# A change to a kernel

A Trainium2 kernel in Tile. Each change is traced through the code before it is run; then its result is given, and at the end why.

## The reference

~~~python
import math
import jax, jax.numpy as jnp
from jax import lax
import numpy as np
D_MODEL = 2048
BATCH = 1
SEQ = 512
DEPTH = 2
N_A_LAYERS = DEPTH // 2
N_B_LAYERS = DEPTH - N_A_LAYERS
S5_WIDTH = D_MODEL
S5_GROUP = 16
S5_GROUPS = S5_WIDTH // S5_GROUP
S5_STATE = 64
DT_MIN = 1e-3
DT_MAX = 1e-1
FOX_HEAD_DIM = 128
FOX_HEADS = D_MODEL // FOX_HEAD_DIM
FOX_WIDTH = FOX_HEADS * FOX_HEAD_DIM
Q_BLOCK = 128
RMS_EPS = 1e-6
NEG_INF = -1e30
kernel_name = "yoco_s5_fox_hybrid"
F32 = jnp.float32
def rmsnorm(x, g):
    xf = x.astype(F32)
    y = xf * lax.rsqrt(jnp.mean(xf * xf, axis=-1, keepdims=True) + RMS_EPS)
    return (y * g.astype(F32)).astype(x.dtype)
def s5_ssm(u, a_re, a_im, log_dt, b_re, b_im, c_re, c_im, d_skip):
    bsz, seq, _ = u.shape
    uf = u.astype(F32).reshape(bsz, seq, S5_GROUPS, S5_GROUP)
    dt = jnp.exp(log_dt.astype(F32))[:, None]
    ar = a_re.astype(F32)
    ai = a_im.astype(F32)
    mag = jnp.exp(ar * dt)
    abar_re = mag * jnp.cos(ai * dt)
    abar_im = mag * jnp.sin(ai * dt)
    den = ar * ar + ai * ai
    nr = abar_re - 1.0
    coef_re = (nr * ar + abar_im * ai) / den
    coef_im = (abar_im * ar - nr * ai) / den
    bu_re = jnp.einsum('bsgc,gpc->bsgp', uf, b_re.astype(F32))
    bu_im = jnp.einsum('bsgc,gpc->bsgp', uf, b_im.astype(F32))
    x_re = coef_re * bu_re - coef_im * bu_im
    x_im = coef_re * bu_im + coef_im * bu_re
    shape_a = (1, seq, S5_GROUPS, S5_STATE)
    a_seq_re = jnp.broadcast_to(abar_re, shape_a)
    a_seq_im = jnp.broadcast_to(abar_im, shape_a)
    def combine(left, right):
        a1r, a1i, b1r, b1i = left
        a2r, a2i, b2r, b2i = right
        return (a2r * a1r - a2i * a1i,
                a2r * a1i + a2i * a1r,
                a2r * b1r - a2i * b1i + b2r,
                a2r * b1i + a2i * b1r + b2i)
    _, _, h_re, h_im = lax.associative_scan(combine, (a_seq_re, a_seq_im, x_re, x_im), axis=1)
    y = (jnp.einsum('bsgp,gcp->bsgc', h_re, c_re.astype(F32))
         - jnp.einsum('bsgp,gcp->bsgc', h_im, c_im.astype(F32)))
    y = y + d_skip.astype(F32).reshape(S5_GROUPS, S5_GROUP) * uf
    return y.reshape(bsz, seq, S5_WIDTH)
def s5_layer(h, g_pre, g_post, w_in, a_re, a_im, log_dt, b_re, b_im, c_re, c_im, d_skip, w_glu, b_glu, w_out):
    xn = rmsnorm(h, g_pre)
    uz = xn @ w_in
    u, z = jnp.split(uz, 2, axis=-1)
    y = s5_ssm(u, a_re, a_im, log_dt, b_re, b_im, c_re, c_im, d_skip)
    y = jax.nn.gelu(y)
    y = y * jax.nn.sigmoid(y @ w_glu.astype(F32) + b_glu.astype(F32))
    y = y.astype(h.dtype) * jax.nn.silu(z)
    return h + rmsnorm(y @ w_out, g_post)
def shared_kv(h, g_kv, w_kv, b_f):
    bsz, seq, _ = h.shape
    kvf = rmsnorm(h, g_kv) @ w_kv
    k = kvf[..., :FOX_WIDTH]
    v = kvf[..., FOX_WIDTH:2 * FOX_WIDTH]
    f_logit = kvf[..., 2 * FOX_WIDTH:]
    k = k.reshape(bsz, seq, FOX_HEADS, FOX_HEAD_DIM).transpose(0, 2, 1, 3)
    v = v.reshape(bsz, seq, FOX_HEADS, FOX_HEAD_DIM).transpose(0, 2, 1, 3)
    log_f = jax.nn.log_sigmoid(f_logit.astype(F32) + b_f.astype(F32))
    cum = jnp.cumsum(log_f, axis=1).transpose(0, 2, 1)
    return k, v, cum
def fox_attention(q, k, v, cum):
    bsz, nh, seq, dh = q.shape
    nblk = seq // Q_BLOCK
    qb = q.reshape(bsz, nh, nblk, Q_BLOCK, dh).transpose(2, 0, 1, 3, 4)
    cb = cum.reshape(bsz, nh, nblk, Q_BLOCK).transpose(2, 0, 1, 3)
    kpos = jnp.arange(seq)
    scale = dh ** -0.5
    def block(args):
        q_i, c_i, i = args
        s = jnp.einsum('bhqd,bhkd->bhqk', q_i, k, preferred_element_type=F32) * scale
        s = s + c_i[..., :, None] - cum[:, :, None, :]
        qpos = i * Q_BLOCK + jnp.arange(Q_BLOCK)
        s = jnp.where(kpos[None, :] <= qpos[:, None], s, NEG_INF)
        p = jax.nn.softmax(s, axis=-1)
        return jnp.einsum('bhqk,bhkd->bhqd', p.astype(v.dtype), v)
    o = lax.map(block, (qb, cb, jnp.arange(nblk)))
    return o.transpose(1, 2, 0, 3, 4).reshape(bsz, nh, seq, dh)
def fox_layer(h, g_pre, g_post, w_in, w_out, k, v, cum):
    bsz, seq, _ = h.shape
    qz = rmsnorm(h, g_pre) @ w_in
    q, z = jnp.split(qz, 2, axis=-1)
    q = q.reshape(bsz, seq, FOX_HEADS, FOX_HEAD_DIM).transpose(0, 2, 1, 3)
    o = fox_attention(q, k, v, cum)
    o = o.transpose(0, 2, 1, 3).reshape(bsz, seq, FOX_WIDTH)
    o = o.astype(h.dtype) * jax.nn.silu(z)
    return h + rmsnorm(o @ w_out, g_post)
def setup_inputs(seed: int = 0) -> dict:
    key = jax.random.key(seed)
    ks = jax.random.split(key, 24)
    nrm = lambda k, shp, s: jax.random.normal(k, shp, F32) * s
    n = jnp.arange(S5_STATE, dtype=F32)
    a_re = -0.5 + nrm(ks[4], (N_A_LAYERS, S5_GROUPS, S5_STATE), 0.01)
    a_im = math.pi * n + nrm(ks[5], (N_A_LAYERS, S5_GROUPS, S5_STATE), 0.01)
    log_dt = jax.random.uniform(ks[6], (N_A_LAYERS, S5_GROUPS), F32, math.log(DT_MIN), math.log(DT_MAX))
    return {
        "x": nrm(ks[0], (BATCH, SEQ, D_MODEL), 1.0),
        "norm_pre": 1.0 + nrm(ks[1], (DEPTH, D_MODEL), 0.02),
        "norm_post": 1.0 + nrm(ks[2], (DEPTH, D_MODEL), 0.02),
        "s5_w_in": nrm(ks[3], (N_A_LAYERS, D_MODEL, 2 * S5_WIDTH), D_MODEL ** -0.5),
        "s5_a_re": a_re,
        "s5_a_im": a_im,
        "s5_log_dt": log_dt,
        "s5_b_re": nrm(ks[7], (N_A_LAYERS, S5_GROUPS, S5_STATE, S5_GROUP), (2 * S5_GROUP) ** -0.5),
        "s5_b_im": nrm(ks[8], (N_A_LAYERS, S5_GROUPS, S5_STATE, S5_GROUP), (2 * S5_GROUP) ** -0.5),
        "s5_c_re": nrm(ks[9], (N_A_LAYERS, S5_GROUPS, S5_GROUP, S5_STATE), S5_STATE ** -0.5),
        "s5_c_im": nrm(ks[10], (N_A_LAYERS, S5_GROUPS, S5_GROUP, S5_STATE), S5_STATE ** -0.5),
        "s5_d": nrm(ks[11], (N_A_LAYERS, S5_WIDTH), 1.0),
        "s5_w_glu": nrm(ks[12], (N_A_LAYERS, S5_WIDTH, S5_WIDTH), S5_WIDTH ** -0.5),
        "s5_b_glu": nrm(ks[13], (N_A_LAYERS, S5_WIDTH), 0.01),
        "s5_w_out": nrm(ks[14], (N_A_LAYERS, S5_WIDTH, D_MODEL), S5_WIDTH ** -0.5),
        "kv_norm": 1.0 + nrm(ks[15], (D_MODEL,), 0.02),
        "kv_w": nrm(ks[16], (D_MODEL, 2 * FOX_WIDTH + FOX_HEADS), D_MODEL ** -0.5),
        "kv_b_f": jax.random.uniform(ks[17], (FOX_HEADS,), F32, 2.0, 7.0),
        "fox_w_in": nrm(ks[18], (N_B_LAYERS, D_MODEL, 2 * FOX_WIDTH), D_MODEL ** -0.5),
        "fox_w_out": nrm(ks[19], (N_B_LAYERS, FOX_WIDTH, D_MODEL), FOX_WIDTH ** -0.5),
    }
def reference(x, norm_pre, norm_post, s5_w_in, s5_a_re, s5_a_im, s5_log_dt, s5_b_re, s5_b_im,
              s5_c_re, s5_c_im, s5_d, s5_w_glu, s5_b_glu, s5_w_out, kv_norm, kv_w, kv_b_f,
              fox_w_in, fox_w_out):
    h = x
    k = v = cum = None
    for layer in range(DEPTH):
        if layer < N_A_LAYERS:
            i = layer
            h = s5_layer(h, norm_pre[layer], norm_post[layer], s5_w_in[i], s5_a_re[i], s5_a_im[i],
                         s5_log_dt[i], s5_b_re[i], s5_b_im[i], s5_c_re[i], s5_c_im[i], s5_d[i],
                         s5_w_glu[i], s5_b_glu[i], s5_w_out[i])
        else:
            if layer == N_A_LAYERS:
                k, v, cum = shared_kv(h, kv_norm, kv_w, kv_b_f)
            j = layer - N_A_LAYERS
            h = fox_layer(h, norm_pre[layer], norm_post[layer], fox_w_in[j], fox_w_out[j], k, v, cum)
    return h
_drawn_inputs = setup_inputs
def setup_inputs(seed=0):
    import zlib
    import numpy as np
    out = dict(_drawn_inputs(seed))
    spreads = {}
    factors = {'s5_a_re': 8.0, 's5_b_glu': 8.0, 'kv_norm': 3.721}
    for name, (base, spread) in spreads.items():
        noise = np.random.default_rng([zlib.crc32(name.encode()), seed]).standard_normal(out[name].shape)
        drawn = base * np.exp(spread * noise) if base else spread * noise
        out[name] = __import__('jax').numpy.asarray(drawn.astype(out[name].dtype))
    for name, factor in factors.items():
        out[name] = (out[name] * factor).astype(out[name].dtype)
    return out
~~~

## The kernel

This version passes the check below. Parts that the changes do not touch are left out, as marked.

~~~python
import math
from contextlib import ExitStack
import numpy as np
import concourse.bass as bass
import concourse.bacc as bacc
import concourse.tile as tile
from concourse import mybir
from concourse.bass_utils import run_bass_kernel_spmd
F32 = mybir.dt.float32
F32R = mybir.dt.float32r
I32 = mybir.dt.int32
AF = mybir.ActivationFunctionType
ALU = mybir.AluOpType
AX = mybir.AxisListType
PSUM = bass.MemoryType.PSUM
DRAM = bass.MemoryType.DRAM
P = 128
S = 512
NQ = 4
CL = 8
NC = S // CL
EPS = 1e-6
MAGIC = 12582912.0
GELU_C = math.sqrt(2.0 / math.pi)
def _series(f, lo, hi, n):
    t = np.cos((2 * np.arange(400) + 1) * np.pi / 800)
    z = 0.5 * (hi - lo) * t + 0.5 * (hi + lo)
    a = np.stack([z ** (i + 1) for i in range(n)], 1)
    sc = np.abs(a).max(0)
    c = np.linalg.lstsq(a / sc, f(z) - 1.0, rcond=None)[0] / sc
    return [float(v) for v in c]
def _f_exp(z):
    return np.exp(z)
def _f_sin(z):
    r = np.sqrt(np.maximum(z, 1e-30))
    return np.sin(r) / r
def _f_cos(z):
    return np.cos(np.sqrt(np.maximum(z, 0)))
def _f_atanh(z):
    r = np.sqrt(np.maximum(z, 1e-30))
    return np.arctanh(r) / r
EXP_C = [1.0, 0.5, 1.0 / 6, 1.0 / 24, 1.0 / 120, 1.0 / 720, 1.0 / 5040]
SIN_C = _series(_f_sin, 0.0, (math.pi / 2) ** 2 * 1.01, 6)
COS_C = _series(_f_cos, 0.0, (math.pi / 2) ** 2 * 1.01, 6)
ATH_C = _series(_f_atanh, 0.0, 1.0 / 9, 7)
# ... lines 46 to 50 left out
class Kern:
    def __init__(self, tc, ctx, D):
        self.tc, self.ctx, self.nc = tc, ctx, tc.nc
        self.D, self.K, self.wb = D, D // P, 2
    def tt(self, out, a, b, op):
        self.nc.vector.tensor_tensor(out, a, b, op=op)
    def stt(self, out, a, s, b, op0, op1):
        self.nc.vector.scalar_tensor_tensor(out, a, s, b, op0=op0, op1=op1)
    def ts(self, out, a, s1, op0, s2=None, op1=None):
        if op1 is None:
            self.nc.vector.tensor_scalar(out, a, s1, None, op0=op0)
        else:
            self.nc.vector.tensor_scalar(out, a, s1, s2, op0=op0, op1=op1)
    def act(self, out, in_, f=AF.Copy, **kw):
        self.nc.scalar.activation(out, in_, f, **kw)
    def horner(self, q, z, cs):
        self.ts(q, z, cs[-1], ALU.mult)
        for c in reversed(cs[:-1]):
            self.stt(q, q, c, z, ALU.add, ALU.mult)
    def exp_acc(self, out, x, t, n, r, q):
        self.ts(x, x, -87.0, ALU.max, 88.0, ALU.min)
        self.ts(t, x, 1.0 / math.log(2.0), ALU.mult, MAGIC, ALU.add)
        self.ts(n, t, MAGIC, ALU.subtract)
        self.stt(r, n, -LN2_HI, x, ALU.mult, ALU.add)
        self.stt(r, n, -LN2_LO, r, ALU.mult, ALU.add)
        self.ts(t, t, 127.0, ALU.add)
        self.ts(n.bitcast(I32), t.bitcast(I32), 23, ALU.logical_shift_left)
        self.horner(q, r, EXP_C)
        self.stt(out, q, 1.0, n, ALU.add, ALU.mult)
# ... lines 80 to 93 left out
    def cmul(self, o_re, o_im, a_re, a_im, b_re, b_im, t1, t2, eng=None):
        e = eng or self.nc.vector
        e.tensor_tensor(t1, a_re, b_re, op=ALU.mult)
        e.tensor_tensor(t2, a_im, b_im, op=ALU.mult)
        e.tensor_tensor(o_re, t1, t2, op=ALU.subtract)
        e.tensor_tensor(t1, a_re, b_im, op=ALU.mult)
        e.tensor_tensor(t2, a_im, b_re, op=ALU.mult)
        e.tensor_tensor(o_im, t1, t2, op=ALU.add)
    def csq_unit(self, o_re, o_im, a_re, a_im, t):
        self.stt(o_im, a_re, 2.0, a_im, ALU.mult, ALU.mult)
        self.stt(t, a_im, -2.0, a_im, ALU.mult, ALU.mult)
        self.ts(o_re, t, 1.0, ALU.add)
    def bank(self, tag="b", name="bank"):
        return self.pp.tile([P, S], F32, tag=tag, name=name, bufs=(3 if tag == "proj" else 5))
    def piece(self, src, scale=None, pool=None, urgent=True, eng=None):
# ... lines 109 to 111 left out
        with self.tc.high_priority() if urgent else ExitStack():
            raw = self.wp.tile(shp, F32, tag="wraw", name="wraw", bufs=4)
# ... lines 114 to 116 left out
            hi = wp.tile(shp, F32R, tag=f"whi{n}", name="whi", bufs=2)
            lo = wp.tile(shp, F32R, tag=f"wlo{n}", name="wlo", bufs=2)
# ... lines 119 to 121 left out
    def stream(self, items, urgent=True):
        self.items, self.ready = list(items), []
        self.ahead(urgent)
    def ahead(self, urgent=True):
        if self.items and len(self.ready) < 1:
            key, w, scale, *eng = self.items.pop(0)
            hk = (8 * P + 64) // w.shape[-1]
            hk = max(n for n in range(1, min(hk, self.K) + 1) if self.K % n == 0)
            pcs = [self.piece(w[:, k:k + hk, :], None if scale is None else scale[:, k:k + hk], None, urgent, *eng)
                   for k in range(0, self.K, hk)]
            self.ready.append((key, pcs))
    def mm3(self, ps, hi, lo, xh, xl, k):
        mm = self.nc.tensor.matmul
        mm(ps, lhsT=hi, rhs=xh, start=(k == 0), stop=False)
        mm(ps, lhsT=lo, rhs=xh, start=False, stop=False)
        mm(ps, lhsT=hi, rhs=xl, start=False, stop=(k == self.K - 1))
    def proj(self, key, xh, xl, parts=None):
        nc, K = self.nc, self.K
# ... lines 140 to 143 left out
        for t0, t1, before in parts or [(0, S, None)]:
# ... lines 145 to 153 left out
        nc, K = self.nc, self.K
# ... lines 155 to 168 left out
    def tok_stage(self, w, g, xh, xl, slot, done, then=None):
        nc, K, D = self.nc, self.K, self.D
        nb = S // P
        gb = self.tp.tile([P, D], F32, tag="gb", name="gb")
        nc.sync.dma_start(gb, bass.AP(g.tensor, g.offset, [[0, P], [1, D]]))
        W = min(S, D)
        nch = D // W
        parts = [(c, 0, W) for c in range(nch - 1)] + [(nch - 1, 0, W // 2), (nch - 1, W // 2, W // 2)]
        ss = [self.cp.tile([P, 1, len(parts)], F32, tag=f"ss{b}", name="ss", bufs=2) for b in range(nb)]
# ... lines 178 to 181 left out
        def mm(ps, b, k, hi, lo):
            bs = slice(b * P, (b + 1) * P)
            nc.tensor.matmul(ps, lhsT=xh[k][:, bs], rhs=hi, start=(k == 0), stop=False)
            nc.tensor.matmul(ps, lhsT=xh[k][:, bs], rhs=lo, start=False, stop=False)
            nc.tensor.matmul(ps, lhsT=xl[k][:, bs], rhs=hi, start=False, stop=(k == K - 1))
        def evac(n, b, ps):
            c, f0, fw = parts[n]
            o = og[c, b][:, f0:f0 + fw]
            junk = self.tp.tile([P, fw], F32, tag="junk", name="junk", bufs=2)
            self.act(junk, ps, AF.Square, accum_out=ss[b][:, 0, n:n + 1])
            self.tt(o, ps, gb[:, c * W + f0:c * W + f0 + fw], ALU.mult)
# ... lines 193 to 218 left out
    def resid(self, b, c, out, o, r, x, last=(3,)):
        if c % 2 if b < S // P - 1 else c in last:
            self.act(o, o, AF.Copy, scale=r)
            self.nc.gpsimd.tensor_tensor(out, o, x, op=ALU.add)
        else:
            self.stt(out, o, r, x, ALU.mult, ALU.add)
    def split(self, src, hi, lo):
        self.act(hi, src)
        self.tt(lo, src, hi, ALU.subtract)
    def rsqrt(self, ss, scale, out_scale=1.0):
        nb = ss.shape[1]
        m = self.cp.tile([P, 4, nb], F32, tag=f"rs_m{nb}", name="rs_m", bufs=2)
# ... lines 231 to 248 left out
    def rows(self, r, out, pool, tag):
        nc = self.nc
        nb = S // P
        rb = pool.tile([P, nb, P], F32, tag=tag, name="rs_b", bufs=2 if tag == "ev" else 1)
        nc.vector.tensor_copy(rb, r.unsqueeze(2).to_broadcast([P, nb, P]))
        ps = self.bank(name="rows")
        for b in range(nb):
            nc.tensor.matmul(ps[:, b * P:(b + 1) * P], lhsT=rb[:, b, :], rhs=self.ident, start=True, stop=True)
        self.act(out, ps)
    def ssm_params(self, i):
        nc, NG = self.nc, self.NG
        sp = self.sp
        A, E, R, CO = self.AP, self.E, self.R, self.CO
        s1 = sp.tile([P, 16, NG], F32, tag="Bt", name="scr1")
        s2 = sp.tile([P, 17, NG], F32, tag="tmp", name="scr2")
        s3 = sp.tile([P, 15, NG], F32, tag="BT", name="scr3")
# ... lines 265 to 293 left out
        def pw(o, a, b, n_=1):
            bb = [A[:, c, :, b:b + 1] for c in (0, 1)]
            if n_ > 1:
                bb = [v.to_broadcast([P, NG, n_]) for v in bb]
            self.cmul(A[:, 0, :, o:o + n_], A[:, 1, :, o:o + n_], A[:, 0, :, a:a + n_], A[:, 1, :, a:a + n_],
                      bb[0], bb[1], w1[:, :, :n_], w2[:, :, :n_])
# ... lines 300 to 313 left out
                  for x in (2, 8))
        e = lambda b: (c[:, :, :, b], si[:, :, :, b])
        self.csq_unit(*e(2), *e(1), g)
        self.csq_unit(*e(4), *e(2), g)
        self.cmul(*e(3), *e(1), *e(2), w3[:, :, :, 0], w4[:, :, :, 0])
        b4 = [v.unsqueeze(3).to_broadcast([P, NG, 2, 3]) for v in e(4)]
        self.cmul(*e(slice(5, 8)), *e(slice(1, 4)), *b4, w3, w4)
        self.ts(E[:, :, 1, 0], E[:, :, 1, 2], -1.0, ALU.mult)
    def ssm_group(self, i, q0, nq):
        nc, sp = self.nc, self.sp
        bc = [P, nq, 32]
        B4 = self.B4 = sp.tile([P, nq, 3, 16], F32, tag="B4", name="B4")
        Ca = sp.tile([P, nq, 16, 2], F32, tag="Ca", name="Ca")
        Cb = sp.tile([P, nq, 16, 2], F32, tag="Cb", name="Cb")
        self.C4 = [v.rearrange("p q c s -> p q (c s)") for v in (Ca, Cb)]
        braw = sp.tile([P, nq, 3, 16], F32, tag="braw", name="braw")
        nc.sync.dma_start(braw[:, :, 1:3], i["ssm_b"][:, q0:q0 + nq])
        nc.sync.dma_start(Ca, i["ssm_c"][:, q0:q0 + nq])
        self.act(braw[:, :, 0], braw[:, :, 2], scale=-1.0)
        co = lambda c: self.CO[:, c, q0:q0 + nq].unsqueeze(2).to_broadcast(bc)
        two = lambda v, s: v[:, :, s:s + 2].rearrange("p q s c -> p q (s c)")
        t = sp.tile(bc, F32, tag="tmp", name="gt")
        self.tt(two(B4, 1), two(braw, 1), co(0), ALU.mult)
        self.tt(t, two(braw, 0), co(1), ALU.mult)
        self.tt(two(B4, 1), two(B4, 1), t, ALU.add)
        self.act(B4[:, :, 0], B4[:, :, 2], scale=-1.0)
        self.act(Cb, Ca[:, :, :, ::-1], scale=-1.0)
        self.act(Ca[:, :, :, 1], Ca[:, :, :, 1], scale=-1.0)
    def ssm_tables(self, i, j):
        nc, sp = self.nc, self.sp
        if j % 4 == 0:
            self.ssm_group(i, NQ * j, min(4 * NQ, self.NG - NQ * j))
        ql = NQ * (j % 4)
        qs = slice(NQ * j, NQ * j + NQ)
        T = {}
        rot = T["rot"] = sp.tile([P, NQ, 3, NC], F32, tag="rot", name="rot")
        rv = rot[:, :, 1:3].rearrange("p q s (a b) -> p q (s a) b", b=8)
        bc = [P, NQ, 16, 8]
        e8 = lambda s: self.E[:, qs, 1, s:s + 2].rearrange("p q s a -> p q (s a)").unsqueeze(3).to_broadcast(bc)
        e1 = lambda s: self.E[:, qs, 0, 1 + s].unsqueeze(2).to_broadcast(bc)
        t = sp.tile(bc, F32, tag="tmp", name="rt")
        self.tt(rv, e8(1), e1(0), ALU.mult)
        self.tt(t, e8(0), e1(1), ALU.mult)
        self.tt(rv, rv, t, ALU.add)
        self.act(rot[:, :, 0], rot[:, :, 2], scale=-1.0)
        dec = T["dec"] = self.dec[j % 2]
        self.act(dec[:, :, :, 1:], self.R[:, qs].unsqueeze(2).unsqueeze(3).to_broadcast([P, NQ, 2, NC - 1]))
        Bt = sp.tile([P, NQ, 2, 16, CL], F32, tag="Bt", name="Bt")
        bv = Bt.rearrange("p q s c t -> p q (s c) t")
        bc = [P, NQ, 32, CL]
        pw = lambda c: self.AP[:, c, qs, 0:CL].unsqueeze(2).to_broadcast(bc)
        vv = lambda s: self.B4[:, ql:ql + NQ, s:s + 2].rearrange("p q s c -> p q (s c)").unsqueeze(3).to_broadcast(bc)
        t = sp.tile(bc, F32, tag="tmp", name="btt")
        self.tt(bv, pw(0), vv(1), ALU.mult)
        self.tt(t, pw(1), vv(0), ALU.mult)
        self.tt(bv, bv, t, ALU.add)
        BT = T["BT"] = sp.tile([P, NQ, 2, P], F32, tag="BT", name="BT")
        for q0 in range(0, NQ, 2):
            bps = self.bank(name="btps").rearrange("p (q c g) -> p q c g", q=2, c=2)
            for q in range(2):
                for c in range(2):
                    nc.tensor.transpose(bps[:, q, c, :], Bt[:, q0 + q, c].rearrange("p c t -> p (c t)"), self.ident)
            self.act(BT[:, q0:q0 + 2], bps)
        return T
    def ssm_kernel(self, j, T):
        nc, sp = self.nc, self.sp
        ql = NQ * (j % 4)
        qs = slice(NQ * j, NQ * j + NQ)
        Et = T["E"] = sp.tile([P, NQ, CL + 1, 16, 2], F32, tag="Et", name="Et", bufs=2)
        ev = Et.rearrange("p q t c s -> p q t (c s)")
        bc = [P, NQ, CL + 1, 32]
        pe = lambda c: self.AP[:, c, qs, :].unsqueeze(3).to_broadcast(bc)
        ve = lambda s: self.C4[s][:, ql:ql + NQ].unsqueeze(2).to_broadcast(bc)
        t = sp.tile(bc, F32, tag="tmp", name="ett")
        self.tt(ev, pe(0), ve(0), ALU.mult)
        self.tt(t, pe(1), ve(1), ALU.mult)
        self.tt(ev, ev, t, ALU.add)
        bb = self.bb[j % 2]
        for h in range(2):
            ph = slice(64 * h, 64 * h + 64)
            self.act(bb[ph, :, :, h, :], self.B4[ph, ql:ql + NQ, 1:3])
        kps = self.bank(name="kps")[:, :P]
        for q in range(NQ):
            for c in range(2):
                nc.tensor.matmul(kps[32 * q:32 * q + 32, :], lhsT=bb[:, q, c].rearrange("p g c -> p (g c)"),
                                 rhs=Et[:, q, 0:CL, :, c].rearrange("p t c -> p (t c)"),
                                 start=(c == 0), stop=(c == 1))
        kt = self.ktp[j % 2]
        self.stt(kt[:, 112:P], self.eye16, self.vec["d"][:, j:j + 1], kps[:, :16], ALU.mult, ALU.add)
        self.act(kt[:, P:240], kps[:, 16:])
        kd = self.dp.tile([8, 16, 240], F32, tag="kd", name="kd", bufs=2)
        nc.sync.dma_start(kd.rearrange("g c n -> (g c) n"), kt)
        M = T["M"] = sp.tile([P, 8, P], F32, tag="M", name="M", bufs=2)
        for g in range(8):
            s = kd[g]
            nc.sync.dma_start(M[:, g, :], bass.AP(s.tensor, s.offset, [[240, 16], [16, 8], [1, P]]))
    def ssm_u(self, j, ps):
        nc, sp = self.nc, self.sp
        u = sp.tile([P, CL, NC], F32, tag="u", name="u", bufs=2)
        self.tt(u.rearrange("p t k -> p k t"), ps.rearrange("p (k t) -> p k t", t=CL),
                self.rstd.rearrange("p (k t) -> p k t", t=CL), ALU.mult)
        ub = self.dp.tile([16, CL, 8, NC], F32, tag="ub", name="ub", bufs=2)
        for t in range(CL):
            nc.sync.dma_start(ub[:, CL - 1 - t].rearrange("c g k -> g c k"), u[:, t, :])
        U = sp.tile([P, 8, NC], F32, tag="U", name="U", bufs=3)
        nc.sync.dma_start(U, ub.rearrange("c t g k -> (c t) g k"))
        return U
    def ssm_scan(self, j, U, T):
        nc, sp = self.nc, self.sp
        xps = [self.bank(name="xps").rearrange("p (q g k) -> p q g k", q=NQ, g=2) for _ in range(2)]
        for c in range(2):
            for q in range(NQ):
                nc.tensor.matmul(xps[c][:, q].rearrange("p g k -> p (g k)"), lhsT=T["BT"][:, q, c, :],
                                 rhs=U[:, 2 * q:2 * q + 2, :].rearrange("p g k -> p (g k)"), start=True, stop=True)
        X = sp.tile([P, NQ, 2, NC], F32, tag="X", name="X")
        for h in range(2):
            ph = slice(64 * h, 64 * h + 64)
            for c in range(2):
                self.act(X[ph, :, c], xps[c][ph, :, h, :])
        rot = T["rot"]
        bc = [P, NQ, 2, NC]
        c_ = rot[:, :, 1:2].to_broadcast(bc)
        t = sp.tile(bc, F32, tag="rt2", name="zt")
        Z = sp.tile(bc, F32, tag="Z", name="Z")
        self.tt(t, rot[:, :, ::-2], X[:, :, ::-1], ALU.mult)
        self.tt(Z, X, c_, ALU.mult)
        self.tt(Z, Z, t, ALU.add)
        G = sp.tile(bc, F32, tag="X", name="G")
        fl = lambda v: v.rearrange("p q c k -> p (q c k)")
        nc.vector.tensor_tensor_scan(fl(G), fl(T["dec"]), fl(Z), 0.0, op0=ALU.mult, op1=ALU.add)
        t = sp.tile(bc, F32, tag="rt2", name="ht")
        W = sp.tile(bc, F32, tag="Z", name="hw")
        self.tt(t, rot[:, :, ::2], G[:, :, ::-1], ALU.mult)
        self.tt(W, G, c_, ALU.mult)
        self.tt(W, W, t, ALU.add)
        H = self.Hbd
        for h in range(2):
            ph = slice(64 * h, 64 * h + 64)
            self.act(H[ph, :, :, h, 1:], W[ph, :, :, :NC - 1])
    def ssm_y(self, j, U, T):
        nc, sp = self.nc, self.sp
        yps = self.bank(name="yps").rearrange("p (g k) -> p g k", k=NC)
        H, Et, M = self.Hbd, T["E"], T["M"]
        for q in range(NQ):
            o = yps[:, 2 * q:2 * q + 2, :].rearrange("p g k -> p (g k)")
            for c in range(2):
                nc.tensor.matmul(o, lhsT=Et[:, q, 1:CL + 1, :, c].rearrange("p t c -> p (t c)"),
                                 rhs=H[:, q, c].rearrange("p g k -> p (g k)"), start=(c == 0), stop=False)
            for g in range(2):
                nc.tensor.matmul(yps[:, 2 * q + g, :], lhsT=M[:, 2 * q + g, :], rhs=U[:, 2 * q + g, :],
                                 start=False, stop=(g == 1))
        a = sp.tile([P, 8, NC], F32, tag="ga", name="ga")
        th = sp.tile([P, 8, NC], F32, tag="gt", name="gt")
        g_ = sp.tile([P, 8, NC], F32, tag="gy", name="gy", bufs=2)
        self.act(a, yps, AF.Square)
        self.act(a, a, AF.Copy, scale=0.044715, bias=1.0)
        self.tt(a, yps, a, ALU.mult)
        self.act(th, a, AF.Tanh, scale=GELU_C)
        self.stt(g_, th, 1.0, yps, ALU.add, ALU.mult)
        for g in range(8):
            nc.sync.dma_start(self.y_d[j][g].rearrange("c t k -> t c k"), g_[:, g, :])
    def silu2(self, out, z):
        self.act(out, z, AF.Tanh, scale=0.5)
        self.stt(out, out, 1.0, z, ALU.add, ALU.mult)
    def setup(self, i):
        nc, K, tc = self.nc, self.K, self.tc
        op = lambda name, **kw: self.ctx.enter_context(tc.tile_pool(name=name, bufs=1, **kw))
        cp = self.cp = op("const")
        self.wp = op("w")
        self.ap_ = op("acts")
        self.dp = op("dram", space=DRAM)
        self.pp = op("psum", space=PSUM)
        names = ["pre0", "pre1", "kv", "d", "b"]
        vecs = cp.tile([P, len(names), K], F32, name="vecs")
        nc.gpsimd.dma_start(vecs, i["vecs"])
        self.ident = cp.tile([P, P], F32, name="ident")
        nc.gpsimd.dma_start(self.ident, i["c_ident"])
        self.eye16 = cp.tile([P, 16], F32, name="eye16")
        nc.gpsimd.dma_start(self.eye16, i["c_eye16"])
        self.vec = {n: vecs[:, x, :] for x, n in enumerate(names)}
        self.rstd = cp.tile([P, S], F32, name="rstd")
        self.y_d = [self.dp.tile([8, 16, CL, NC], F32, name=f"y_d{k}") for k in range(K)]
        self.z_d = [self.dp.tile([P, S], F32, name=f"z_d{k}") for k in range(K)]
        self.h_d = [self.dp.tile([P, K * P], F32, name=f"h_d{b}") for b in range(S // P)]
    def act_tile(self, which, k, dt=F32R):
        return self.ap_.tile([P, S], dt, tag=f"{which}{k}", name=f"{which}{k}")
    def load(self, src, name):
        t = self.tp.tile([P, S], F32, tag="ld", name=name, bufs=3)
        self.nc.sync.dma_start(t, src)
        return t
    def order_a(self):
        K = self.K
        n0 = max(1, K // 4)
        n1 = max(1, K // 5)
        seq = [("z", j) for j in range(max(1, n0 - 1))]
        seq += [("u", j) for j in range(min(2, K))]
        z = n0
        seq += [("z", j) for j in range(max(1, n0 - 1), n0)]
        seq += [("tab", 0), ("ker", 0)]
        for s in range(K):
            seq.append(("scan", s))
            if s + 2 < K:
                seq.append(("u", s + 2))
            elif z < K:
                seq.append(("z", z))
                z += 1
            seq.append(("y", s))
            if s + 1 < K:
                seq.append(("tab", s + 1))
            while z < K - n1 and (z - n0) < (K - n0 - n1) * (s + 1) / K:
                seq.append(("z", z))
                z += 1
            if s + 1 < K:
                seq.append(("ker", s + 1))
        return seq + [("z", j) for j in range(z, K)]
    def phase_a(self, i):
        nc, K, tc = self.nc, self.K, self.tc
        self.NG = NQ * K
        with ExitStack() as ctx:
            sp = self.sp = ctx.enter_context(tc.tile_pool(name="ssm", bufs=1))
            self.AP = sp.tile([P, 2, self.NG, CL + 1], F32, name="apow")
            self.E = sp.tile([P, self.NG, 2, 3, 8], F32, name="phasors")
            self.R = sp.tile([P, self.NG], F32, name="rdec")
            self.CO = sp.tile([P, 3, self.NG], F32, name="coef")
            seq = self.order_a()
            ws = [((c, j), i["w_in"][j + (K if c == "z" else 0)], None) for c, j in seq if c in "uz"]
            xin = [("ga", 1), ("gt", 1), ("X", 1), ("Z", 1), ("rt2", 1), ("gy", 2), ("gy", 2),
                   ("u", 2), ("u", 2), ("U", 3), ("U", 3), ("U", 3), ("zt", 2), ("zt", 2)]
            zero = sp.tile([P, S], F32, tag="BT", name="zero")
            nc.vector.memset(zero, 0.0)
            warm = self.bank(name="warm")
            for _ in range(3):
                nc.tensor.matmul(warm, lhsT=zero[:, :P], rhs=zero, start=True, stop=True)
            hk = min(8, K)
            q4 = min(4, K)
            two, xh, xl = [[], []], [], []
            hl = {}
            def w_part(n, k0):
                if k0 % hk == 0:
                    shp = [P, hk, P]
                    raw = self.wp.tile(shp, F32, tag="wraw", name="wraw", bufs=4)
                    p2, th, tl, b = (self.wp, "whi", "wlo", 2) if k0 == 0 else (sp, "M", "Et", 2)
                    hl[n] = (raw, p2.tile(shp, F32R, tag=th, name="whi", bufs=b),
                             p2.tile(shp, F32R, tag=tl, name="wlo", bufs=b))
                    two[n].append(hl[n][1:])
                r, h, l = (v[:, k0 % hk:k0 % hk + q4] for v in hl[n])
                nc.sync.dma_start(r, ws[n][1][:, k0:k0 + q4, :])
                self.act(h, r)
                self.tt(l, r, h, ALU.subtract)
            def x_part(k):
                tg, nb_ = xin[k % len(xin)]
                x = sp.tile([P, S], F32, tag=tg, name="xin", bufs=nb_)
                nc.sync.dma_start(x, i["xT"][k])
                h, l = self.act_tile("ah", k), self.act_tile("al", k)
                g = self.vec["pre0"][:, k:k + 1]
                self.act(h, x, AF.Copy, scale=g)
                self.stt(l, x, g, h, ALU.mult, ALU.subtract)
                xh.append(h)
                xl.append(l)
            for k in range(0, K, q4):
                w_part(0, k)
                x_part(k)
                x_part(k + 1)
                w_part(1, k)
                for k_ in range(k + 2, k + q4):
                    x_part(k_)
            self.weng = nc.sync
            self.stream(ws[2:], urgent=False)
            self.weng = nc.gpsimd
            first = [self.bank("proj", "proj") for _ in range(2)]
            for k in range(K):
                for ps, pcs in zip(first, two):
                    hi, lo = pcs[k // hk]
                    self.mm3(ps, hi[:, k % hk, :], lo[:, k % hk, :], xh[k], xl[k], k)
            self.dec = [sp.tile([P, NQ, 2, NC], F32, name=f"dec{b}") for b in range(2)]
            self.bb = [sp.tile([P, NQ, 2, 2, 16], F32, name=f"bb{b}") for b in range(2)]
            self.ktp = [sp.tile([P, 240], F32, name=f"ktp{b}") for b in range(2)]
            self.Hbd = sp.tile([P, NQ, 2, 2, NC], F32, name="hbd")
            for t in self.dec + self.bb + self.ktp + [self.Hbd]:
                nc.gpsimd.memset(t, 0.0)
            T, U = {}, {}
            for n, (c, j) in enumerate(seq):
                if n < 2:
                    ps = first[n]
                elif c in "zu":
                    ps = self.proj((c, j), xh, xl)
                if n == 0:
                    nch = self.D // S if self.D > S else 1
                    wd = self.D // nch
                    ss = self.cp.tile([P, S // P, nch], F32, tag="ss", name="ss0", bufs=2)
                    for b in range(S // P):
                        for q in range(nch):
                            tg, nb_ = (("gy", 2), ("u", 2), ("U", 3))[(b * nch + q) % 3]
                            x = sp.tile([P, wd], F32, tag=tg, name="xs", bufs=nb_)
                            nc.sync.dma_start(x, i["x"][b * P:(b + 1) * P, q * wd:(q + 1) * wd])
                            self.act(x, x, AF.Square, accum_out=ss[:, b, q:q + 1])
                    with tc.high_priority():
                        rstd = self.rsqrt(ss, 1.0 / self.D)
                if (c, j) == ("z", K - 1):
                    self.z_last = ps
                elif c == "z":
                    z = sp.tile([P, S], F32, tag="zt", name="zt", bufs=2)
                    self.act(z, ps)
                    (nc.sync if n < 2 else nc.scalar).dma_start(self.z_d[j], z)
                elif c == "u":
                    if j == 0:
                        self.rows(rstd, self.rstd, sp, "ga")
                    U[j] = self.ssm_u(j, ps)
                elif c == "tab":
                    T[j] = self.ssm_tables(i, j)
                elif c == "ker":
                    self.ssm_kernel(j, T[j])
                elif c == "scan":
                    self.ssm_scan(j, U[j], T[j])
                elif c == "y":
                    self.ssm_y(j, U[j], T[j])
                if n == 0:
                    self.ssm_params(i)
    def load_y(self, i, pool):
        nc, K = self.nc, self.K
        yh, yl, pcs = [], [], []
        nat = lambda v: v.rearrange("p (k t) -> p t k", t=CL)
        tk = lambda v: v.rearrange("p (t k) -> p t k", t=CL)
        ys = [pool.tile([P, S], F32, name=f"yld{k}") for k in range(K)]
        for k, y in enumerate(ys):
            nc.sync.dma_start(y, self.y_flat(k))
        hk = min(8, K)
        for k, y in enumerate(ys):
            if k % hk == 0:
                pcs.append(self.piece(i["w_glu"][0][:, k:k + hk, :], urgent=False))
            h, l = self.act_tile("ah", k), self.act_tile("al", k)
            self.act(nat(h), tk(y))
            self.tt(nat(l), tk(y), nat(h), ALU.subtract)
            yh.append(h)
            yl.append(l)
            if k == hk - 1:
                z = pool.tile([P, S], F32, name="z_last")
                self.act(z, self.z_last)
                nc.scalar.dma_start(self.z_d[K - 1], z)
        self.stream([(("g", f), i["w_glu"][f], None) for f in range(1, K)])
        self.ready.insert(0, (("g", 0), pcs))
        return yh, yl
    def y_flat(self, k):
        return self.y_d[k].rearrange("g c t k -> (g c) (t k)")
    def phase_b(self, i, yh, yl):
        nc, K, tp = self.nc, self.K, self.tp
        nat = lambda v: v.rearrange("p (k t) -> p t k", t=CL)
        tk = lambda v: v.rearrange("p (t k) -> p t k", t=CL)
        hb = self.cp.tile([P, K], F32, name="hb")
        self.ts(hb, self.vec["b"], 0.5, ALU.mult)
        for f in range(K):
            z = self.load(self.z_d[f], "zld")
            y = self.load(self.y_flat(f), "yld2")
            t1 = tp.tile([P, S], F32, tag="t1", name="gth", bufs=2)
            self.tt(z, z, self.rstd, ALU.mult)
            self.act(t1, z, AF.Tanh, scale=0.5)
            self.stt(z, t1, 1.0, z, ALU.add, ALU.mult)
            self.tt(nat(z), nat(z), tk(y), ALU.mult)
            ps = self.proj(("g", f), yh, yl)
            th = tp.tile([P, S], F32, tag="t1", name="gth", bufs=2)
            self.act(th, ps, AF.Tanh, scale=0.25, bias=hb[:, f:f + 1])
            self.stt(th, th, 1.0, z, ALU.add, ALU.mult)
            self.split(th, self.BH[:, f], self.BL[:, f])
    def phase_c(self, i):
        nc, K, D, tp = self.nc, self.K, self.D, self.tp
        BH, BL = self.BH, self.BL
        nb = S // P
        W = min(S, D)
        nch, nf = D // W, W // P
        xs = {}
        for b in range(nb):
            for c in range(nch):
                x = xs[c, b] = self.act_tile("ah", nb * c + b, F32)[:, :W]
                nc.sync.dma_start(x, i["x"][b * P:(b + 1) * P, c * W:(c + 1) * W])
        ss2 = self.cp.tile([P, nb, nch], F32, tag="ss", name="ss2", bufs=2)
        hs = {}
        def done(b, og, ss):
            with self.tc.high_priority():
                r = self.rsqrt(ss, 1.0 / (64.0 * D), 0.125)
                for c in range(nch):
                    self.resid(b, c, og[c], og[c], r, xs[c, b], ())
                    hs[c, b] = og[c]
            for c in range(nch):
                nc.gpsimd.dma_start(self.h_d[b][:, c * W:(c + 1) * W], og[c])
        def then(b):
            for c in range(nch):
                ps = self.bank("b" if c % 2 else "proj", "hT")[:, :W].rearrange("p (f t) -> p f t", t=P)
                for f in range(nf):
                    nc.tensor.transpose(ps[:, f], hs[c, b][:, f * P:(f + 1) * P], self.ident)
                o = (slice(None), slice(c * nf, (c + 1) * nf), slice(b * P, (b + 1) * P))
                self.split(ps, BH[o], BL[o])
            for c in range(nch):
                junk = tp.tile([P, W], F32, tag="junk", name="junk", bufs=2)
                self.act(junk, hs[c, b], AF.Square, accum_out=ss2[:, b, c:c + 1])
        slot = lambda n: self.act_tile("al", n, F32)[:, :W]
        self.tok_stage(i["w_out"], i["g_post0"], self.bh, self.bl, slot, done, then)
        items = self.items_d(i)
        self.stream([w + (nc.gpsimd,) for w in items])
        t2 = (nb - 2) * P
        self.ps0 = self.proj(("k", 0), self.bh, self.bl,
                             [(0, t2, None), (t2, S, lambda: (then(nb - 2), then(nb - 1)))])
        self.rcol = self.rsqrt(ss2, 1.0 / D)
    def order_d(self):
        K = self.K
        out = []
        for h in range(K):
            if h % 2 == 0:
                steps = "ktqovszt" if h else "kvqzs"
            elif h == K - 1:
                steps = "qkoszo" if h > 1 else "qtkoszo"
            else:
                steps = "koqzs" if h > 1 else "ktqozs"
            out += [(c, h) for c in steps]
        return out
    def items_d(self, i):
        K = self.K
        kv, g1 = self.vec["kv"], self.vec["pre1"]
        src = {"k": lambda h: (i["kv_k"][h], kv), "q": lambda h: (i["w_fox"][h], g1),
               "v": lambda h: (i["kv_v"][h // 2 - 1] if h else i["kv_vf"], kv), "z": lambda h: (i["w_fox"][K + h], g1)}
        return [((c, h),) + src[c](h) for c, h in self.order_d() if c in src]
    def forget(self, i, ps):
        nc, cp, K = self.nc, self.cp, self.K
# ... lines 736 to 740 left out
        self.mask = cp.tile([P, P], F32, name="mask")
# ... lines 742 to 759 left out
    def cumulate(self, tri, ones, lf, row):
        nc, cp, K = self.nc, self.cp, self.K
# ... lines 762 to 768 left out
        self.cq = cp.tile(shp, F32, name="cq")
# ... lines 770 to 774 left out
        self.c_d = self.dp.tile([16, S], F32, name="c_d")
        nc.sync.dma_start(self.c_d, row)
    def gates(self, h):
        nc, ap = self.nc, self.atp
        nb = S // P
        src = self.c_d[h]
        B = ap.tile([P, nb, P], F32, tag="ck", name="ck")
        nc.sync.dma_start(B.rearrange("p b k -> p (b k)"), bass.AP(src.tensor, src.offset, [[0, P], [1, S]]))
        Bm = ap.tile([P, nb, P], F32, tag="ckm", name="ckm")
        nc.gpsimd.tensor_tensor(Bm, B, self.mask.unsqueeze(1).to_broadcast([P, nb, P]), op=ALU.add)
        return B.rearrange("p b k -> p (b k)"), Bm
    def scores(self, h, kh, kl, qh, ql):
# ... lines 787 to 790 left out
        st = ap.tile([P, 3, nb], F32, tag="sst", name="sst", bufs=2)
        for b in range(nb):
# ... lines 793 to 798 left out
            with self.tc.high_priority():
# ... lines 800 to 803 left out
                p = ap.tile([P, w], F32, tag=f"P{b}", name=f"P{b}")
# ... lines 805 to 808 left out
                self.ts(p, p, rs, ALU.mult)
            Ps.append(p)
        return Ps
    def transp(self, Ps):
# ... lines 813 to 815 left out
        for k in range(nb):
# ... lines 817 to 820 left out
            h = ap.tile([P, n], F32R, tag=f"PTh{k}", name=f"PTh{k}")
            l = ap.tile([P, n], F32R, tag=f"PTl{k}", name=f"PTl{k}")
            self.split(tp[:, :n], h, l)
            out.append((h, l))
        return out
    def pv(self, h, PT, vh, vl, silz):
# ... lines 827 to 836 left out
        t = self.atp.tile([P, S], F32, tag="ev", name="oz", bufs=2)
# ... lines 838 to 841 left out
    def phase_d(self, i):
        nc, K, tc = self.nc, self.K, self.tc
        hh, hl, cp = self.bh, self.bl, self.cp
        oh, ol = [], []
        with ExitStack() as ctx:
            ap = self.atp = ctx.enter_context(tc.tile_pool(name="att", bufs=1, reuse_waits="tile"))
            def pair(ps, tag, s):
                e = ap.tile([P, S], F32, tag="ev", name=f"{tag}e", bufs=2)
                self.stt(e, ps, s, self.rstd, ALU.mult, ALU.mult)
                a = ap.tile([P, S], F32R, tag=f"{tag}h", name=f"{tag}h")
                b = ap.tile([P, S], F32R, tag=f"{tag}l", name=f"{tag}l")
                self.split(e, a, b)
                return a, b
            nb = S // P
            st = {}
            def step_t():
                st["PT"] = self.transp(st["Ps"])
            def halves(between):
                return [(0, S // 2, None), (S // 2, S, between)]
            for c, h in self.order_d():
# ... lines 862 to 866 left out
                elif c == "v":
                    vh = ap.tile([P, nb, 2 * P], F32R, tag="vh", name="vh")
                    vl = ap.tile([P, nb, 2 * P], F32R, tag="vl", name="vl")
# ... lines 870 to 879 left out
                elif c == "z":
                    ps = self.proj((c, h), hh, hl, halves(step_t) if h == K - 1 else
                                   halves(lambda: self.cumulate(*gates)) if h == 0 else None)
                    z = ap.tile([P, S], F32, tag="ev", name="ze", bufs=2)
                    sz = ap.tile([P, S], F32, tag="sz", name="sz")
# ... lines 885 to 890 left out
                else:
                    a, b = self.pv(len(oh), st["PT"], vh, vl, sz)
                    oh.append(a)
                    ol.append(b)
        return oh, ol
    def phase_e(self, i, out, oh, ol):
        nc, D = self.nc, self.D
        nb = S // P
        W = min(S, D)
        nch = D // W
        hs = {}
        hb, ob = (self.bp.tile([P, D // P * S], F32, tag=t, name=t + "e") for t in ("BH", "BL"))
# ... lines 903 to 907 left out
        def done(b, og, ss):
            r = self.rsqrt(ss, 1.0 / (4.0 * D), 0.5)
            for c in range(nch):
                h = hs[c, b]
                self.resid(b, c, h, og[c], r, h)
                nc.sync.dma_start(out[b * P:(b + 1) * P, c * W:(c + 1) * W], h)
        self.tok_stage(i["w_fo"], i["g_post1"], oh, ol, lambda n: flat(ob, n), done)
    def run(self, i, out):
# ... lines 916 to 919 left out
        pool = lambda c, n: c.enter_context(tc.tile_pool(name=n, bufs=1, reuse_waits="tile"))
# ... lines 921 to 923 left out
        self.BH, self.BL = (self.bp.tile([P, self.K, S], F32R, tag=n, name=n) for n in ("BH", "BL"))
# ... lines 925 to 936 left out
def layouts(inp):
    g = {k: np.ascontiguousarray(np.asarray(v)) for k, v in inp.items()}
    D = g["x"].shape[-1]
    K = D // P
    c = np.ascontiguousarray
    def wt(w, n=P):
        return c(w.reshape(K, P, -1, n).transpose(2, 1, 0, 3))
    def wc(w):
        return c(w.reshape(K, P, -1, min(S, D)).transpose(2, 1, 0, 3))
    def vec(v):
        return v.reshape(K, P).T
# ... lines 948 to 955 left out
    H = K
# ... lines 957 to 965 left out
    NG = D // 32
    def st(v):
        return v.reshape(NG, P).T
# ... lines 969 to 978 left out
def build(nc, arrays, D):
    K = D // P
    ins = {k: nc.dram_tensor(k, v.shape, mybir.dt.from_np(v.dtype), kind="ExternalInput").ap()
           for k, v in arrays.items()}
    out = nc.dram_tensor("out", (S, D), F32, kind="ExternalOutput").ap()
    with tile.TileContext(nc) as tc, ExitStack() as ctx:
        Kern(tc, ctx, D).run(ins, out)
def kernel(**inputs):
    arrays, D = layouts(inputs)
    nc = bacc.Bacc("TRN2", target_bir_lowering=False, num_devices=1)
    build(nc, arrays, D)
    r = run_bass_kernel_spmd(nc, [arrays], core_ids=[0])
    return np.asarray(r.results[0]["out"]).reshape(1, S, D)
~~~

## The check

Each version is built for the chip and then run in the instruction-level simulator with its race detector on. The run must end, and the outputs must be finite and agree with the reference within bounds. A version can fail by a data race, a semaphore race, a deadlock, NaN or inf, wrong values, a read of memory that it has not written, or a refusal by the build. The simulator fills memory that was never written with NaN and refuses most reads of bytes that still belong to an earlier tile. Tile gives a tile its slot at its first write; tiles of one tag take their slots in the order in which the code first writes them, while other ready work may be reordered; a deadlock over slots is found when the kernel is built.

## Change 1, to the kernel above

~~~diff
--- before.py
+++ after.py
@@ -512,12 +512,13 @@
         seq += [("tab", 0), ("ker", 0)]
         for s in range(K):
             seq.append(("scan", s))
+            if s:
+                seq.append(("y", s - 1))
             if s + 2 < K:
                 seq.append(("u", s + 2))
             elif z < K:
                 seq.append(("z", z))
                 z += 1
-            seq.append(("y", s))
             if s + 1 < K:
                 seq.append(("tab", s + 1))
             while z < K - n1 and (z - n0) < (K - n0 - n1) * (s + 1) / K:
@@ -525,7 +526,8 @@
                 z += 1
             if s + 1 < K:
                 seq.append(("ker", s + 1))
-        return seq + [("z", j) for j in range(z, K)]
+        rest = [("z", j) for j in range(z, K)]
+        return seq + rest[:1] + [("y", K - 1)] + rest[1:]
     def phase_a(self, i):
         nc, K, tc = self.nc, self.K, self.tc
         self.NG = NQ * K
~~~

### Trace

1. The diff touches only `order_a`.
- Hunk 1a adds `("y", s - 1)` directly after `("scan", s)` for s ≥ 1.
- Hunk 1b removes `("y", s)` from behind the u/z step. Together these move `ssm_y(j)` past `tab j+1`, `ker j+1` and `scan j+1`. Affected: `self.Hbd`, tags "U" (bufs 3), "Et" and "M" (bufs 2), "ga", "gt", "gy", PSUM tag "b" (bufs 5), `y_d`.
- Hunk 2 places `("y", K-1)` after the first leftover z step.

2. Sequence with D = 2048: K = 16, n0 = 4, n1 = 3. Head: z0 z1 z2 u0 u1 z3 tab0 ker0.
- s=0: scan0, u2, tab1, z4 (0 < 9/16), ker1.
- s=1: scan1, y0, u3, tab2, z5, ker2.
- s=8: scan8, y7, u10, tab9, any z due, ker9.
- The while loop reaches z = 12 by s=13 (9·14/16 = 7.875, so z − 4 = 8).
- s=14: scan14, y13, z12 (elif), tab15, ker15. The while is off since z = 13 is not below 13.
- s=15: scan15, y14, z13.
- rest = z14, z15, so the tail is z14, y15, z15.
Every y appears once. The u/z order is unchanged, so `ws` still matches the `proj` calls; the body of `proj` is left out.

3. What does `ssm_y(j)` read, and who wrote it last? The line is `H, Et, M = self.Hbd, T["E"], T["M"]`. `T` is passed as `T[j]`, a dict per j, so `Et` and `M` are handles for step j. `U[j]` is also per j. `H` is different: `self.Hbd = sp.tile([P, NQ, 2, 2, NC], F32, name="hbd")` is allocated once, whereas `dec`, `bb` and `ktp` come in pairs indexed `j % 2`.

4. Can the "Et" and "M" slots deadlock? Both have two slots, and the startup `whi`/`wlo` tiles in them are last read by the `first` matmuls. Et0 (ker0) and Et1 (ker1) fill both slots. Et2 is first written in ker2 at s=1, after y0 in code order, and y0 is the last reader of Et0. In general Et(s+1) takes the slot of Et(s−1), freed by y(s−1) earlier in the same trip. M runs the same way, so two slots suffice.

5. Tag "U", three slots. U(s+2) is written after y(s−1). At s=0 U0, U1, U2 are live. At s=1 y0 frees U0, then u3 takes that slot. At s=13 U15 follows y12, with U13 and U14 live. The count peaks at exactly three, because the new line stands before the u step.

6. Single-slot tags. `rot` and `BT` of step j are last read in scan j, which still precedes tab j+1. "ga", "gt" and "gy" are written and consumed inside `ssm_y`. On PSUM tag "b", `xps` (two banks), `yps`, `btps` and `kps` are each evacuated within their own function, so no bank is held longer. `self.z_last` is on the last step, as before. Nothing here blocks.

7. Does y(j) still see the state of scan j in `Hbd`? The writer is `self.act(H[ph, :, :, h, 1:], W[ph, :, :, :NC - 1])` in `ssm_scan`, with no index by j. The reader is `rhs=H[:, q, c].rearrange("p g k -> p (g k)")` in `ssm_y`. New code order: scan0 writes H, scan1 overwrites the same bytes, then y0 reads them. At s=8, y7 reads the H of scan8. At s=15, y14 reads the H of scan15, and y15 then reads it correctly. So y0 to y14 multiply `Et` of step j with the carried state of step j+1, which belongs to other SSM groups and other input channels.

8. How does that show? Tile derives its dependencies from the traced accesses to the tile, so y0's matmuls wait on scan1's write as a read after write, and scan2's write waits on y0's read. The accesses are ordered, which rules out a race. Is a cycle possible? scan1 needs U1, T[1] and tags X, Z, rt2, none of which wait on y0, so there is none. All bytes of `Hbd` are written, by `nc.gpsimd.memset(t, 0.0)` and the scans, and it is one tile throughout. The values are finite decayed states of similar size, and `gelu` through Tanh keeps them finite.

9. Is the error large enough? The `Et·H` term carries everything from earlier chunks of CL = 8 tokens. With a_re near −4 and dt from 1e-3 to 1e-1, |ar·dt| runs from 0.004 to 0.4, so the memory spans about 2.5 to 250 tokens. For most groups the carried term dominates the SSM response. It is wrong in 15 of 16 channel blocks for every chunk k ≥ 1, and it passes through `w_glu` and `w_out` into all output channels of those chunks. The `d` skip term softens the relative error but does not remove it.

10. Weighing. The slot counts close exactly (steps 4 to 6), so the build should succeed and the run end. The one fault, `Hbd` overwritten before its reader, is certain on every schedule and is ordered, written and finite. The expected first failure is a mismatch against the reference.

Verdict before the run: it gives wrong values (chance of passing: 3 in 100).

### Result

The version gave wrong values.

~~~text
output 0 (1, 512, 2048): relative error 4.271e-02 (under 2e-2 is asked for); farthest at (0, 344, 804): -1.4642205238342285 for -2.0700340270996094
~~~

## Trying a fix

Step 7 found this fault: the single `self.Hbd` is overwritten by scan j+1 before `ssm_y(j)` reads it, which gives the relative error 4.271e-02 against 2e-2. The repair must put the `Hbd` write of scan j+1 behind y(j); copying then, rather than adding a second `Hbd`, needs no memory.

~~~diff
--- before.py
+++ after.py
@@ -447,5 +447,7 @@
         self.tt(W, G, c_, ALU.mult)
         self.tt(W, W, t, ALU.add)
-        H = self.Hbd
+        self.hw = W
+    def ssm_carry(self):
+        H, W = self.Hbd, self.hw
         for h in range(2):
             ph = slice(64 * h, 64 * h + 64)
@@ -628,6 +630,10 @@
                 elif c == "scan":
                     self.ssm_scan(j, U[j], T[j])
+                    if j == 0:
+                        self.ssm_carry()
                 elif c == "y":
                     self.ssm_y(j, U[j], T[j])
+                    if j + 1 < K:
+                        self.ssm_carry()
                 if n == 0:
                     self.ssm_params(i)
~~~

The order becomes scan j+1, y(j), copy of W(j+1) into `Hbd`, then scan j+2, so every y meets its own state; step 0 copies directly. The new burden is that W holds the one slot of tag "Z" past y(j). Its next writer is scan j+2, behind the copy in code order, so no cycle over slots arises. No tile is added. A new race is the remaining, small risk. Chance of passing: 92 in 100.

The patched version passed the check.

The run confirms that the postponed copy gives every y its own state and that holding W in tag "Z" closes no cycle over slots; the patched version was not run on a chip. It cures the fault and keeps scan j+1 traced before y(j). It gives up writing `Hbd` within the scan, and W occupies its slot longer. A pair of `Hbd` tiles indexed `j % 2` is another place to mend, for 4096 more bytes per partition.

## Why change 1 failed

The deciding rule comes from the code: with one `Hbd`, the write of state j must be traced before y(j), and the write of state j+1 after it. Before the change, `("y", s)` stood in the same trip as `("scan", s)`, which protected these lines. A chip would compute the same wrong numbers, since the fault lies in program order (not run).

The trace in hindsight. Step 7 decided it, and its reading of the order of scans and reads holds. Step 6 files "gy" under the single-slot tags although it has `bufs=2`, which changes nothing in its conclusion. The result bears out steps 4 to 6 as far as the build and the run ended, and it settles the size question of step 9: the error is about twice the bound. Step 2 leaned on the left-out body of `proj`, and said so; the patched version passed with the same u/z order. Step 9's claim that the carried term dominates for most groups was an estimate that no run shows.

To carry over. When a reordering delays a consumer past the next trip's producer, list every buffer that the consumer reads and check whether it is per trip or a single persistent tile such as `self.Hbd`. Tile orders the accesses to that tile as traced, so the mistake shows as wrong values, not as a race.
